# A change to a kernel

A Trainium2 kernel in raw Bass. Each change is traced through the code before it is run; then its result is given, and at the end why.

## The inputs

From the reference program:

~~~python
D_MODEL = 1024
BATCH = 1
SEQ = 512
DEPTH = 2
DEC_BATCH = 8
DEC_SEQ = 1
PAST_LEN = 4096
PAGE_SIZE = 128
F32 = jnp.float32
EPS = 1e-6
N_EVEN = (DEPTH + 1) // 2
N_ODD = DEPTH // 2
H_RET = 4
DK_RET = D_MODEL // 8
DV_RET = 2 * DK_RET
RET_CHUNK = 128
H_DIFF = 4
DH_DIFF = D_MODEL // 16
DV_DIFF = 2 * DH_DIFF
Q_BLOCK = 128
ROPE_THETA = 10000.0
RET_QK = H_RET * DK_RET
RET_V = H_RET * DV_RET
DIFF_QK = H_DIFF * 2 * DH_DIFF
DIFF_V = H_DIFF * DV_DIFF
EVEN_IN = 2 * RET_QK + 2 * RET_V + 2 * DIFF_QK + DIFF_V
EVEN_MIX = RET_V + DIFF_V
EVEN_SPLITS = (RET_QK, 2 * RET_QK, 2 * RET_QK + RET_V, 2 * RET_QK + 2 * RET_V,
               2 * RET_QK + 2 * RET_V + DIFF_QK, 2 * RET_QK + 2 * RET_V + 2 * DIFF_QK)
GMLP_E = 3 * D_MODEL
GMLP_GROUPS = 8
GMLP_CHUNK = 128
D_FF = 4 * D_MODEL
kernel_name = "hybrid_retention_diffattn_gmlp_decode_step"
~~~

The reference program's inputs, by name, type and shape:

~~~text
x_prompt: float32 [1, 512, 1024]
x_sample: float32 [8, 1, 1024]
state_ret: float32 [1, 8, 4, 128, 256]
cache_k: float32 [1, 320, 128, 4, 128]
cache_v: float32 [1, 320, 128, 4, 128]
page_table: int32 [8, 32]
rms_mix_g: float32 [2, 1024]
rms_ffn_g: float32 [2, 1024]
w_ffn_up: float32 [2, 1024, 4096]
w_ffn_down: float32 [2, 4096, 1024]
w_in_even: float32 [1, 1024, 4608]
w_out_even: float32 [1, 1536, 1024]
q_norm_g: float32 [1, 64]
k_norm_g: float32 [1, 64]
lam_q1: float32 [1, 64]
lam_k1: float32 [1, 64]
lam_q2: float32 [1, 64]
lam_k2: float32 [1, 64]
subln_g: float32 [1, 128]
w_in_odd: float32 [1, 1024, 6144]
ln_v_g: float32 [1, 3072]
ln_v_b: float32 [1, 3072]
w_s: float32 [1, 8, 128, 128]
b_s: float32 [1, 8, 128]
w_out_odd: float32 [1, 3072, 1024]
~~~

## The kernel

This version passes the check below. Parts that the changes do not touch are left out, as marked.

~~~python
import math
from contextlib import ExitStack
import concourse.bass as bass
import numpy as np
from concourse import mybir
DT = mybir.dt
F32, F32R, I32 = DT.float32, DT.float32r, DT.int32
ACT = mybir.ActivationFunctionType
ALU = mybir.AluOpType
AXX = mybir.AxisListType.X
P = 128
D = 1024
SEQ = 512
NS = 8
T = SEQ + NS
HALF = T // 2
KD = D // P
NT = SEQ // P
D_FF, E_G = 4096, 3072
PAST, PAGE = 4096, 128
NPAGES = PAST // PAGE
EPS = 1e-6
H = 4
DKR, DVR = 128, 256
DH = 64
# ... lines 26 to 28 left out
KC, CW = 4, 256
AHEAD = 3
N_IN, N_V = 18, 12
IN_COLS = ([3072 + CW * i for i in range(6)] + [CW * i for i in range(4)]
           + [c + CW * h for h in range(H) for c in (1024, 2048)])
PHASES = {}
def _phases():
    at = 0
# ... lines 37 to 40 left out
        PHASES[name] = (at, groups, macros)
# ... lines 42 to 46 left out
MID = ["up00", "up01", "u0", "u1", "up10", "up11"]
MID0 = {n: 2 * sum(PHASES[m][2] for m in MID[:i]) for i, n in enumerate(MID)}
GP = 2
# ... lines 50 to 56 stand in the diff
def kv_step(j):
    out = []
    if j < NG:
# ... lines 60 to 67 stand in the diff
        out.append(("soft3", j // GPS - 1))
    v = j - LAG
    if v >= 0:
# ... lines 71 to 76 stand in the diff
    for m in ROPED:
# ... lines 78 to 85 stand in the diff
        if 2 <= i < len(UNITS) + 2:
            after[at].append(("dB", i - 2))
        if 1 <= i < len(UNITS) + 1:
# ... lines 89 to 93 left out
    for h in range(H):
        line = [(11 + 2 * h, t) for t in range(NT + 1)] + [(12 + 2 * h, 0)]
        for i, at in enumerate(line):
            if i >= 2:
                after[at].append(("rC", h, i - 2))
            if 1 <= i < NT + 1:
                after[at].append(("rB", h, i - 1))
# ... lines 101 to 111 stand in the diff
    return after
AFTER = plan()
ORDER = [s for m in range(N_IN + 1) for t in range(NT + 1) for s in AFTER[m, t]]
TURN_FILL = {s: i for i, s in enumerate([s for s in ORDER if s[0] in ("turn", "dB")])}
OUT_FILL = {s: i for i, s in enumerate([s for s in ORDER if s[0] in ("qb", "snew", "dB", "rB", "pvT")])}
def constants():
    f = np.float32
    i = np.arange(P)
    ident = np.eye(P, dtype=f)
    causal = np.greater_equal(i[None, :], i[:, None]).astype(f)
# ... lines 122 to 128 stand in the diff
    g = np.array(GAMMA, np.float64)
    xi = np.ones((P, NT + 1, H))
# ... lines 131 to 141 stand in the diff
def wait(eng, sem, value):
    if isinstance(value, int) and value <= 0:
        return
    eng.wait_ge(sem, value)
# ... lines 146 to 163 left out
class Chain:
    def __init__(self, eng, sem):
        self.eng, self.sem, self.n = eng, sem, 0
    def __call__(self, ins):
        self.n += 1
        ins.then_inc(self.sem, 1)
        self.eng.wait_ge(self.sem, self.n)
class Chunk:
    def __init__(self, first, per, i, off):
        self.n = first + off + per * i
        self.slot = (first + off) % 4
        self.landed = 16 * ((first + off) // 2 + 1) + 8 * per * i
# ... lines 176 to 182 stand in the diff
            def __init__(self, start, end=None):
                self.at, self.end = (start + 31) & ~31, end or LIMIT
            def __call__(self, name, shape, dt=F32):
                tile = nc.alloc_sbuf_tensor_at(name, shape, dt, offset=self.at)
                self.at = (self.at + 4 * int(np.prod(shape[1:])) + 31) & ~31
                assert self.at <= self.end + 31, (name, self.at - self.end)
                return tile
        r = Region(nc.sbuf_base)
# ... lines 191 to 197 stand in the diff
        xg_hi = r("xg_hi", [P, KD, T], F32R)
        xg_lo = r("xg_lo", [P, KD, T], F32R)
        ones = r("ones", [P, P])
# ... lines 201 to 208 left out
        rstdB = r("rstdB", [P, T])
        sq = r("sq", [P, 2, T])
        sqsum = r("sqsum", [P, T])
# ... lines 212 to 224 stand in the diff
        rkn = r("rkn", [P, NT, 512])
        pq = r("pq", [P, 2, 512])
        aT = r("aT", [P, 512])
        over1 = r.at
        qT = r("qT", [P, H, SEQ])
        kT = r("kT", [P, H, SEQ])
        dvn = r("dvn", [P, NT, 512])
        over2 = r.at
# ... lines 233 to 244 stand in the diff
        vst = r("vst", [81, P])
        r = Region(over1, over2)
        ro = r("ro", [P, NT, 1024])
# ... lines 248 to 263 left out
        OTs, pn, zp, vTs, snw = (tiny[:, 64 * i:64 * i + 64] for i in range(5))
        rr = tiny[:, 320:340]
        mxm, nmx, zz, rz, rsd, mv = (tiny[:, 340 + 2 * i:342 + 2 * i] for i in range(6))
        dn4, so4, so4r = tiny[:, 352:356], tiny[0:NS, 356:360], tiny[0:NS, 360:364]
# ... lines 268 to 274 stand in the diff
        tmp2 = r("tmp2", [P, 2, T])
        bst5 = r("bst5", [P, 5, N_V, 6])
        sTs = r("sTs", [P, 24, NS])
# ... lines 278 to 291 left out
        wsr = r("wsr", [P, 8, P])
# ... lines 293 to 298 left out
        ps = ctx.enter_context(nc.psum_tensor("ps", [P, 8, 512], F32))
        NAT, PV, PAIR, TURN, OUT = (0, 1), (2, 3), (4, 5), 6, 7
# ... lines 301 to 304 left out
        def sem(name):
            return ctx.enter_context(nc.semaphore(name))
        const_loaded, x_loaded, vec_loaded, row_loaded, pt_loaded = (
            sem(n) for n in ("const_loaded", "x_loaded", "vec_loaded", "row_loaded", "pt_loaded"))
        raw_loaded = [sem(f"raw_loaded{i}") for i in range(2)]
        hi_made, lo_made, chunk_multiplied = sem("hi_made"), sem("lo_made"), sem("chunk_multiplied")
        xg_hi_made, xg_lo_made = sem("xg_hi_made"), sem("xg_lo_made")
        nat_ready, nat_read, acc_read = sem("nat_ready"), sem("nat_read"), sem("acc_read")
        sq_made, sq_summed = sem("sq_made"), sem("sq_summed")
        stat_ready, root_made, rstd_made = sem("stat_ready"), sem("root_made"), sem("rstd_made")
        mid_made, mid_hi_made, mid_lo_made, gelu_made = (
            sem(n) for n in ("mid_made", "mid_hi_made", "mid_lo_made", "gelu_made"))
        pro_turned, pro_copied, pro_root, pro_set = (sem(n) for n in ("pro_turned", "pro_copied", "pro_root", "pro_set"))
        lam_sums, lam_exps, lam_made = sem("lam_sums"), sem("lam_exps"), sem("lam_made")
        act_chain, dve_chain = sem("act_chain"), sem("dve_chain")
        turn_ready, turn_read, out_ready, out_read, pair_ready = (
            sem(n) for n in ("turn_ready", "turn_read", "out_ready", "out_read", "pair_ready"))
# ... lines 322 to 327 stand in the diff
        row_max, all_max, shifted, exped, o_copied, snew_rows = (
            sem(n) for n in ("row_max", "all_max", "shifted", "exped", "o_copied", "snew_rows"))
        d_max, d_exp, d_mixed, d_sq, d_ss, d_root, d_done = (
            sem(n) for n in ("d_max", "d_exp", "d_mixed", "d_sq", "d_ss", "d_root", "d_done"))
        r_masked, r_state, r_stats, r_root, r_done, ret_stored = (
            sem(n) for n in ("r_masked", "r_state", "r_stats", "r_root", "r_done", "ret_stored"))
        s_zeroed, s_turned, s_placed, k_masked, outer_ready, state_made, s_out = (
            sem(n) for n in ("s_zeroed", "s_turned", "s_placed", "k_masked", "outer_ready", "state_made", "s_out"))
        s0_loaded = [sem(f"s0_loaded{i}") for i in range(2)]
        s0_stored = [sem(f"s0_stored{i}") for i in range(2)]
        so_stats, so_root, so_done = sem("so_stats"), sem("so_root"), sem("so_done")
        f_z, f_squared, f_ss, f_root, f_done = (sem(n) for n in ("f_z", "f_squared", "f_ss", "f_root", "f_done"))
        mix_ready, mix_hi, mix_lo = sem("mix_ready"), sem("mix_hi"), sem("mix_lo")
# ... lines 341 to 343 left out
        ein_ready, ein_read, lnrow_used, gate_loaded, lnb_loaded = (
            sem(n) for n in ("ein_ready", "ein_read", "lnrow_used", "gate_loaded", "lnb_loaded"))
        y_turned, y_copied, stored = sem("y_turned"), sem("y_copied"), sem("stored")
        SCALE = float(DH) ** -0.5
# ... lines 348 to 357 left out
        def lo(dve, c):
            if isinstance(c.n, int) and c.n >= CHUNKS:
                return
            dve.wait_ge(hi_made, c.n + 1)
            dve.tensor_tensor(w_lo[:, c.slot], raw[:, c.slot % 2], w_hi[:, c.slot].bitcast(F32),
                              ALU.subtract).then_inc(lo_made, 1)
        def multiplied(name, mac):
            c0, groups, _ = PHASES[name]
# ... lines 366 to 368 left out
        def _(sp):
            sp.dma_start(cst[:, :], consts).then_inc(const_loaded, 16)
            for row, v in ((0, rms_mix_g), (16, rms_ffn_g), (32, ln_v_g), (56, ln_v_b), (80, subln_g)):
                n = int(np.prod(v.shape)) // P
                sp.dma_start(vst[row:row + n, :], v.rearrange("l (k p) -> (l k) p", p=P)).then_inc(vec_loaded, 16)
            sp.dma_start(xss[:, :], xs_dram).then_inc(x_loaded, 16)
            sp.dma_start(xst[:, :, :], x_prompt[0].rearrange("(t p) d -> p t d", p=P)).then_inc(x_loaded, 16)
            def chunk_in(c, w, g, at):
# ... lines 377 to 385 stand in the diff
                    for mm in range(per):
                        for g in range(groups):
                            chunk_in(Chunk(c0, groups * per, i, groups * mm + g), w, g, CW * per * i + CW * mm)
                repeat(sp, macros // per, step, first=1)
            def mlp(layer):
                for h in range(2):
                    stream(f"up{layer}{h}", w_ffn_up[layer][:, 2048 * h:2048 * h + 2048], 2)
                    stream(f"dn{layer}{h}", w_ffn_down[layer][2048 * h:2048 * h + 2048, :], 2)
            stream("oe", w_out_even[0], 4)
            mlp(0)
            stream("v", w_in_odd[0][:, E_G:2 * E_G], 2)
            for h in range(2):
                stream(f"u{h}", w_in_odd[0][:, 1536 * h:1536 * h + 1536], 2)
                stream(f"oo{h}", w_out_odd[0][1536 * h:1536 * h + 1536, :], 4)
            mlp(1)
# ... lines 401 to 408 stand in the diff
                sp.wait_ge(s0_stored[i], 16 * NS // 2)
        @block.gpsimd
        def _(pool):
            pool.memset(ones[:, :], 1.0).then_inc(pro_set, 1)
            pool.dma_start(ptb[:, :], page_table.rearrange("s n -> (s n)").unsqueeze(0)).then_inc(pt_loaded, 16)
            pool.dma_start(sug[:, :], subln_g[0].partition_broadcast(P)).then_inc(row_loaded, 16)
            for i, v in enumerate((q_norm_g, k_norm_g)):
# ... lines 416 to 439 stand in the diff
                if n == 0:
                    wait(pool, stat_ready, e - 1)
                    pool.tensor_copy(sqsum[:, :], sq[:, k % 2, :]).then_inc(sq_summed, 1)
                else:
                    pool.wait_ge(sq_summed, k)
                    pool.tensor_tensor(sqsum[:, :], sqsum[:, :], sq[:, k % 2, :], ALU.add).then_inc(sq_summed, 1)
# ... lines 446 to 465 left out
            def gate(half):
                name = f"u{half}"
                def make(b, n):
                    pool.wait_ge(gelu_made, n + (MID0[name] - MID0["u0"] + 1))
                    wait(pool, mid_lo_made, n + (MID0[name] - 1))
# ... lines 471 to 478 left out
            pool.wait_ge(ret_stored, 16 * H)
            for n in range(KD):
                add_square(1, n)
# ... lines 482 to 488 stand in the diff
                           ).then_inc(gate_loaded, 16)
            pool.dma_start(lnrow[:, :], ln_v_g[0].partition_broadcast(NS)).then_inc(gate_loaded, 16)
            pool.wait_ge(lnrow_used, 1)
# ... lines 492 to 498 left out
        def _(act):
# ... lines 500 to 519 left out
            act.activation(rootN, ssN, ACT.Sqrt, scale=1.0 / D, bias=EPS).then_inc(pro_root, 1)
            act.wait_ge(lam_sums, 1)
            act.activation(lamv[:, 2:4], lamv[:, 0:2], ACT.Exp).then_inc(lam_exps, 1)
            def evacuate(m, t):
# ... lines 524 to 529 left out
                func = ACT.Copy
                if m in ROPED:
                    i = ROPED.index(m)
# ... lines 533 to 539 stand in the diff
                    dst = dvn[:, t, cols] if t < NT else svs[:, cols]
                else:
                    h, gate = (m - 10) // 2, (m - 10) % 2
                    cols = slice(DVR * h, DVR * h + DVR)
                    if gate:
                        func = ACT.Silu
                        if t < NT:
                            wait(act, r_done, NT * (h - 1) + t + 1)
                        dst = sg[:, t, :] if t < NT else srg[:, cols]
                    else:
# ... lines 550 to 559 left out
                        dst = rv[:, 1 - h % 2, t, :] if t < NT else srv[:, cols]
                act.activation(dst, src, func, scale=rstdN[rows, t:t + 1]).then_inc(nat_read, 1)
            def act_step(step):
                kind, i = step[0], step[1] if len(step) > 1 else None
                if kind == "rope" and i < 4:
                    n = ROPED.index(i)
                    act.wait_ge(nat_read, 5 * (i + 1))
                    wait(act, roped, n)
                    act.activation(swp[:, :, :], stg[:, n % 3], ACT.Square).then_inc(rope_squared, 1)
                    act.wait_ge(rope_summed, n + 1)
                    act.activation(rr, rr, ACT.Sqrt, scale=1.0 / DH, bias=EPS).then_inc(rope_rooted, 1)
                elif kind == "turn":
                    hh = step[2]
                    act.wait_ge(turn_ready, TURN_FILL[step] + 1)
                    dst = {0: qT, 2: kT, 6: rqT, 8: rkT}[i & ~1][:, 2 * (i % 2) + hh, :]
                    act.activation(dst, ps[:, TURN, :], ACT.Copy).then_inc(turn_read, 1)
                    if i in (2, 3) and hh == 1:
# ... lines 577 to 583 stand in the diff
                elif kind == "qb":
                    wait(act, k_scored, GPS * (i - 1))
                    act.wait_ge(out_ready, OUT_FILL[step] + 1)
                    act.activation(Qb[:, i % 2, :], ps[:, OUT, :], ACT.Copy).then_inc(out_read, 1)
                elif kind == "snew":
                    act.wait_ge(out_ready, OUT_FILL[step] + 1)
# ... lines 590 to 601 stand in the diff
                    q = UNITS[i][0]
                    nk = P * (q + 1)
                    act.wait_ge(d_max, i + 1)
                    if i:
                        act.wait_ge(turn_ready, TURN_FILL["dB", i - 1] + 1)
                    for m in range(2):
                        e = act.activation(pq[:, m, 0:nk], ps[:, PAIR[m], 0:nk], ACT.Exp, bias=nmx[:, m:m + 1],
                                           scale=SCALE, accum_out=zz[:, m:m + 1])
# ... lines 610 to 724 left out
            c0, _, macros = PHASES["v"]
            def v_step(i):
                for mm in range(2):
# ... lines 728 to 732 left out
                    for t in range(NT + 1):
                        if t < NT:
                            act.wait_ge(nat_ready, NT * mac + (NT * N_IN + t + 1))
# ... lines 736 to 738 left out
                        dst = vn[:, t, span(CW * mac, CW)] if t < NT else vs[:, span(CW * mac, CW)]
                        act.activation(dst, ps[rows, t, 0:CW], ACT.Gelu, scale=rstdN[rows, t:t + 1]).then_inc(nat_read, 1)
# ... lines 741 to 744 left out
            act.wait_ge(R_ready, 1)
            act.activation(RB[:, 0:4, :], ps[:, 7, :].rearrange("p (g t) -> p g t", g=4), ACT.Copy)
# ... lines 747 to 753 stand in the diff
            mlp(1, 3, None)
            for k in range(KD):
# ... lines 756 to 758 left out
            for i in range(2):
                act.wait_ge(y_turned, KD + 1 + i)
                act.activation(yss[:, 512 * i:512 * i + 512], ps[0:NS, 4 + i, :], ACT.Copy).then_inc(y_copied, 1)
        @block.vector
        def _(dve):
# ... lines 764 to 785 left out
            def rope_step(m):
# ... lines 787 to 817 left out
                chain(dve.tensor_tensor(xa[:, :, 1, :], xa[:, :, 1, :], sa[:, :, 1, :], ALU.add))
                if not diff:
                    dec = (C["xi"] if m < 8 else C["kd"]).rearrange("p (t h) -> p t h", h=H)[:, :, 2 * (m % 2):2 * (m % 2) + 2]
# ... lines 821 to 826 stand in the diff
                dve.tensor_copy(row[:, cols], x[0:NS, NT, :]).then_inc(roped, 1)
            def dve_step(step):
                kind, i = step[0], step[1] if len(step) > 1 else None
                if kind == "rope":
# ... lines 831 to 865 stand in the diff
                    for m in range(2):
                        last = dve.tensor_reduce(mxm[:, m:m + 1], ps[:, PAIR[m], 0:nk], AXX, ALU.max)
                    chain(last)
                    wait(dve, d_exp, i)
                    dve.tensor_scalar(nmx, mxm, -SCALE, None, ALU.mult).then_inc(d_max, 1)
# ... lines 871 to 896 left out
                    dve.tensor_tensor(scm[:, :], ps[:, PAIR[0], 0:P], C["causal"], ALU.mult).then_inc(r_masked, 1)
# ... lines 898 to 907 left out
                elif kind == "rB":
                    c = NT * step[1] + step[2]
                    dve.wait_ge(out_ready, OUT_FILL[step] + 1)
                    dve.tensor_copy(onat[:, :], ps[:, OUT, 0:DVR]).then_inc(out_read, 1)
                    dve.wait_ge(out_read, OUT_FILL[step] + 1)
                    chain(dve.bn_stats(bst, onat[:, :]))
                    wait(dve, r_root, c)
                    dve.bn_aggr(mv, bst).then_inc(r_stats, 1)
                elif kind == "rC":
# ... lines 917 to 920 left out
                    out = ro[:, n, DVR * h:DVR * h + DVR]
                    chain(dve.tensor_scalar(out, onat[:, :], mv[:, 0:1], rsd[:, 1:2], ALU.subtract, ALU.mult))
# ... lines 923 to 935 stand in the diff
            def mask_keys(s):
                wait(dve, outer_ready, s - 1)
                dve.tensor_scalar(kmask[:, s % 2, :], srk, ident[0:NS, s:s + 1], None, ALU.mult).then_inc(k_masked, 1)
# ... lines 939 to 1019 left out
            def expand(name, gelu, e=None):
                c0, groups, macros = PHASES[name]
                def step(i):
                    for mm in range(2):
# ... lines 1024 to 1029 left out
                        for b in range(2):
                            n = 4 * i + 2 * mm + b
                            wait(dve, mid_made, n + (MID0[name] - 1))
# ... lines 1033 to 1038 left out
                repeat(dve, macros // 2, step, first=1)
            def mlp(layer, e, following):
                expand(f"up{layer}0", False, e)
# ... lines 1042 to 1047 stand in the diff
            def v_step(i):
                for mm in range(2):
                    splits(c0, 4, i, 2 * mm)
# ... lines 1051 to 1054 left out
                    for t in range(NT + 1):
                        dve.wait_ge(nat_read, 5 * mac + (5 * N_IN + t + 1))
# ... lines 1057 to 1072 left out
            dve.wait_ge(v_root, 1)
            chain(dve.reciprocal(lnr, lnr))
            for t in range(NT):
# ... lines 1076 to 1082 stand in the diff
            dve.wait_ge(R_copied, 1)
            def gate_block(c):
                g = c // 3
# ... lines 1086 to 1089 left out
                dve.scalar_tensor_tensor(blk, ps[:, 1 + c % 4, :].rearrange("p (t c) -> p t c", t=NT),
                                         vecs[:, LG + c:LG + c + 1], tb[:, c % 2, :].unsqueeze(1).broadcast_to([P, NT, P]),
                                         ALU.mult, ALU.add).then_inc(ein_read, 1)
# ... lines 1093 to 1106 left out
        def _(pe):
# ... lines 1108 to 1122 left out
            def natural(m_chunks, t, bank):
                tok = slice(P * t, P * t + (P if t < NT else NS))
                out = ps[0:P if t < NT else NS, bank, 0:CW]
                for g in range(2):
                    for k in range(KC):
                        kk, slot = KC * g + k, m_chunks[g].slot
# ... lines 1129 to 1136 left out
            def pe_step(step):
                kind, i = step[0], step[1] if len(step) > 1 else None
# ... lines 1139 to 1146 left out
                elif kind == "qb":
                    pe.wait_ge(roped, 2)
                    wait(pe, out_read, OUT_FILL[step])
                    pe.matmul(ps[:, OUT, :], ident[0:NS, i:i + 1].broadcast_to([NS, P]), sqs, start=True, stop=True
                              ).then_inc(out_ready, 1)
                elif kind == "snew":
                    pe.wait_ge(snew_rows, 1)
                    wait(pe, out_read, OUT_FILL[step])
                    pe.matmul(ps[:, OUT, 0:64], ones[0:NS, :], sexp, start=True, stop=True).then_inc(out_ready, 1)
# ... lines 1156 to 1174 stand in the diff
                    q, h = UNITS[i]
                    nk = P * (q + 1)
                    if i == 0:
                        pe.wait_ge(turn_read, TURN_FILL["turn", 3, 1] + 1)
                    wait(pe, d_exp, i)
                    for m in range(2):
                        rows, out = slice(DH * m, DH * m + DH), ps[:, PAIR[m], 0:nk]
                        pe.matmul(out, qT[rows, h, P * q:P * q + P], kT[rows, h, 0:nk], start=True, stop=False,
                                  skip_group_check=True)
                        last = pe.matmul(ps[:, PAIR[m], nk - P:nk], ident, C["hide"], start=False, stop=True,
                                         skip_group_check=True)
# ... lines 1186 to 1273 left out
            def wide(name, per, src_hi, src_lo, ready, counts, e=None, first=1):
                c0, groups, macros = PHASES[name]
                def step(i):
                    for mm in range(per):
                        s = mm % 2
                        wait(pe, acc_read, 2 * per * i + (BLOCK0[name] + 2 * mm - 2))
                        for g in range(groups):
# ... lines 1281 to 1283 left out
                            for blk in range(2):
                                for k in range(KC):
                                    for hf in range(2):
                                        tok = slice(HALF * hf, HALF * hf + HALF)
                                        out = ps[:, 4 * s + 2 * blk + hf, 0:HALF]
                                        kk, cols = KC * g + k, slice(P * blk, P * blk + P)
# ... lines 1290 to 1293 left out
                                        mm_ = pe.matmul(out, wl, xh, start=False, stop=kk == KC * groups - 1,
                                                        skip_group_check=True)
# ... lines 1296 to 1301 left out
            def squares(e):
                pe.wait_ge(sq_summed, KD * e)
                pe.wait_ge(acc_read, BLOCK0[{1: "up00", 2: "u0", 3: "up10"}[e]])
                if e == 2:
                    for t in range(NT + 1):
                        rows = P if t < NT else NS
                        pe.matmul(ps[0:rows, 5, t:t + 1], sqsum[:, P * t:P * t + rows], ones[:, 0:1], start=True, stop=True,
                                  skip_group_check=True)
# ... lines 1310 to 1320 left out
            c0, _, macros = PHASES["v"]
            def v_step(i):
                for mm in range(2):
                    mac = 2 * i + mm
                    cs = [Chunk(c0, 4, i, 2 * mm + g) for g in range(2)]
                    pe.wait_ge(lo_made, cs[1].n + 1)
                    for t in range(NT + 1):
                        if isinstance(mac, int) and mac == 0:
                            pe.wait_ge(xg_lo_made, KD * 3)
                            pe.wait_ge(acc_read, BLOCK0["u0"])
                        else:
                            pe.wait_ge(nat_read, 5 * mac + (5 * N_IN - 5 + t + 1))
                        natural(cs, t, t)
                        if isinstance(mac, int) and mac == 0 and t == 1:
# ... lines 1335 to 1341 stand in the diff
            pe.wait_ge(ws_masked, 1)
            pe.wait_ge(nat_read, 5 * (N_IN + N_V))
            for g in range(8):
# ... lines 1345 to 1348 left out
            for c in range(24):
                wait(pe, ein_read, c - 3)
# ... lines 1351 to 1355 left out
            for c in range(24):
                last = pe.matmul(ps[:, 5, NS * c:NS * c + NS], vs[:, P * c:P * c + P], dg[:, c // 3, :], start=True, stop=True,
                                 skip_group_check=True)
# ... lines 1359 to 1377 left out
_INS = ["x_prompt", "x_sample", "state_ret", "cache_k", "cache_v", "page_table", "rms_mix_g", "rms_ffn_g", "w_ffn_up",
        "w_ffn_down", "w_in_even", "w_out_even", "q_norm_g", "k_norm_g", "lam_q1", "lam_k1", "lam_q2", "lam_k2", "subln_g",
        "w_in_odd", "ln_v_g", "ln_v_b", "w_s", "b_s", "w_out_odd"]
# ... lines 1381 to 1387 stand in the diff
        arrays[f"in_{name}"] = a
# ... lines 1389 to 1394 stand in the diff
~~~

## The check

Each version is built for the chip and then run in the instruction-level simulator with its race detector on. The run must end, and the outputs must be finite and agree with the reference within bounds. A version can fail by a data race, a semaphore race, a deadlock, NaN or inf, wrong values, a read of memory that it has not written, or a refusal by the build. The simulator fills memory that was never written with NaN and refuses most reads of bytes that still belong to an earlier tile. The race detector takes semaphore waits and drains, with what follows from them, as order. Queue order serves between TensorE's matmuls and transposes, except in the row-tile case below; on another engine it does not order a compute instruction's write after an earlier compute instruction's read, whatever the distance. It also counts as data races, when nothing orders them, two engines on one PSUM bank and 32-partition quadrant, reads included; two matmuls from different row tiles of one tiling mode into one bank and quadrant; and two Pool instructions in which different Q7 cores both read or both write the same 16 partitions, the cores being counted from each operand's start partition. A wait on an engine's compute instruction covers its earlier compute instructions. Most reads of SBUF or PSUM bytes last written under another tensor's name are refused, padding included.

## Change 1, to the kernel above

~~~diff
--- before.py
+++ after.py
@@ -50,7 +50,7 @@
 GPS = NPAGES // GP
 NG = NS * GPS
 LAG = GPS + 2
-KSLOTS, VSLOTS = 2, 2
+KSLOTS, VSLOTS = 3, 3
 STEPS = NG + LAG
 ROPED = (0, 1, 2, 3, 6, 7, 8, 9)
 UNITS = [(q, h) for q in range(NT) for h in range(H)]
@@ -60,8 +60,8 @@
         out.append(("K", j))
         if (j + 1) % GPS == 0:
             out.append(("soft1", j // GPS))
-            if j // GPS + 2 < NS:
-                out.append(("qb", j // GPS + 2))
+        if j >= GPS and j % GPS == 4 and j // GPS + 1 < NS:
+            out.append(("qb", j // GPS + 1))
     if j >= GPS and j % GPS == 0 and j // GPS <= NS:
         out.append(("soft2", j // GPS - 1))
     if j >= GPS and j % GPS == 1 and j // GPS <= NS:
@@ -71,6 +71,8 @@
         out.append(("V", v))
         if (v + 1) % GPS == 0:
             out.append(("pvT", v // GPS))
+    if 0 <= v + 1 < NG:
+        out.append(("split", v + 1))
     return out
 def plan():
     after = {(m, t): [] for m in range(N_IN + 1) for t in range(NT + 1)}
@@ -78,8 +80,8 @@
         after[m + 1, 0].append(("rope", m))
         after[m + 2, 0].append(("turn", m, 0))
         after[m + 2, 1].append(("turn", m, 1))
-    after[3, 1].append(("qb", 0))
-    after[3, 2].append(("qb", 1))
+    after[2, 3].append(("qb", 0))
+    after[2, 4].append(("qb", 1))
     after[4, 1].append(("snew",))
     slots = [(m, t) for m in range(6, 11) for t in range(NT + 1)]
     for i, at in enumerate(slots):
@@ -101,11 +103,12 @@
             if i < NT:
                 after[at].append(("rA", h, i))
     step = 0
-    for m in range(4, N_IN):
+    for m in range(3, N_IN):
         for t in range(NT + 1):
             for _ in range(2):
-                after[m, t] += kv_step(step)
-                step += 1
+                if step < STEPS:
+                    after[m, t] += kv_step(step)
+                    step += 1
     while step < STEPS:
         after[N_IN, NT] += kv_step(step)
         step += 1
@@ -122,7 +125,7 @@
     hide = np.where(i[None, :] > i[:, None], f(-1e30), f(0)).astype(f)
     pos = np.concatenate([np.arange(SEQ), np.full(P, PAST)]).astype(f)
     def tables(d):
-        inv = (f(1.0) / np.power(f(10000.0), np.arange(0, d, 2, dtype=f) / f(d)).astype(f)).astype(f)
+        inv = (f(1.0) / np.power(10000.0, np.arange(0, d, 2) / d).astype(f)).astype(f)
         ang = (pos[:, None] * inv[None, :]).astype(f)
         return tuple(fn(ang).astype(f).reshape(NT + 1, P, d // 2).transpose(1, 0, 2).reshape(P, -1)
                      for fn in (np.cos, np.sin))
@@ -131,11 +134,12 @@
     kd = np.full((P, NT + 1, H), DKR ** -0.5)
     xi[:, :NT] = (g[None, :] ** (i[:, None] + 1.0))[:, None]
     kd[:, :NT] *= (g[None, :] ** -(i[:, None] + 1.0))[:, None]
-    parts = [ident, causal, hide, *tables(DKR), *tables(DH), xi.reshape(P, -1).astype(f), kd.reshape(P, -1).astype(f)]
+    fold = np.equal(i[:, None] % NS, np.arange(NS)[None, :]).astype(f)
+    parts = [ident, causal, hide, fold, *tables(DKR), *tables(DH), xi.reshape(P, -1).astype(f), kd.reshape(P, -1).astype(f)]
     return np.concatenate(parts, axis=1).astype(f)
 CONST_AT = {}
 NCONST = 0
-for _n, _w in (("ident", P), ("causal", P), ("hide", P), ("cosr", 5 * 64), ("sinr", 5 * 64), ("cosd", 5 * 32),
+for _n, _w in (("ident", P), ("causal", P), ("hide", P), ("fold", NS), ("cosr", 5 * 64), ("sinr", 5 * 64), ("cosd", 5 * 32),
                ("sind", 5 * 32), ("xi", 20), ("kd", 20)):
     CONST_AT[_n] = (NCONST, _w)
     NCONST += _w
@@ -176,7 +180,7 @@
 def build(nc, x_prompt, x_sample, state_ret, cache_k, cache_v, page_table, rms_mix_g, rms_ffn_g, w_ffn_up, w_ffn_down,
           w_in_even, w_out_even, q_norm_g, k_norm_g, lam_q1, lam_k1, lam_q2, lam_k2, subln_g, w_in_odd, ln_v_g,
           ln_v_b, w_s, b_s, w_out_odd, consts,
-          y_prompt, y_sample, ret_prompt, ret_sample, k_prompt, v_prompt, k_sample, v_sample, gv_sample):
+          y_prompt, y_sample, ret_prompt, ret_sample, k_prompt, v_prompt, k_sample, v_sample, gv_sample, x_kept):
     with ExitStack() as ctx:
         LIMIT = nc.sbuf_usable_end
         class Region:
@@ -191,7 +195,9 @@
         cst = r("cst", [P, NCONST])
         C = {n: cst[:, a:a + w] for n, (a, w) in CONST_AT.items()}
         ident = C["ident"]
+        x_at = r.at
         xT = r("xT", [P, KD, T])
+        x_end = r.at
         raw = r("raw", [P, 2, KC, CW])
         w_hi = r("w_hi", [P, 4, KC, CW], F32R)
         w_lo = r("w_lo", [P, 4, KC, CW], F32R)
@@ -212,13 +218,15 @@
         base = r.at
         r = Region(shared, base)
         swp = r("swp", [P, 5, CW])
-        osb = r("osb", [NS, 512])
+        osb = r("osb", [2 * NS, 512])
         gqk = r("gqk", [P, 2, DH])
         sug = r("sug", [P, P])
         r = Region(base)
-        kbuf = r("kbuf", [P, KSLOTS, GP, 512])
-        vbuf = r("vbuf", [P, VSLOTS, GP, 512])
-        Sc = r("Sc", [P, 3, NPAGES + 1, 8])
+        vat = r.at + (KSLOTS - 1) * GP * 2048
+        kbuf = [r(f"kbuf{i}", [P, GP, 512]) for i in range(KSLOTS - 1)]
+        vbuf = [r(f"vbuf{i}", [P, GP, 512]) for i in range(VSLOTS - 1)]
+        Sc = r("Sc", [P, 2, NPAGES + 1, 8])
+        Ps = r("Ps", [P, 2, NPAGES, 2 * NS], F32R)
         Qb = r("Qb", [P, 2, 512])
         rqT = r("rqT", [P, H, SEQ])
         rkT = r("rkT", [P, H, SEQ])
@@ -233,12 +241,21 @@
         stg = r("stg", [P, 3, 5, CW])
         r.at = over2 + 4 * 4096
         end2 = r.at
-        smp = r("smp", [NS, 5, 512])
-        sqs, sks, svs, srq, srk = (smp[:, i, :] for i in range(5))
-        tiny = r("tiny", [P, 560])
+        smp = r("smp", [NS, 4, 512])
+        sqs, sks, svs, srq = (smp[:, i, :] for i in range(4))
+        srk = sks
+        tiny = r("tiny", [P, 490])
         doN = r("doN", [P, NT, 512])
         srg = r("srg", [NS, 1024])
         ptb = r("ptb", [1, NS * NPAGES], I32)
+        r = Region(x_at, x_end)
+        kbuf.append(r(f"kbuf{KSLOTS - 1}", [P, GP, 512]))
+        vbuf.append(r(f"vbuf{VSLOTS - 1}", [P, GP, 512]))
+        v_hi = r("v_hi", [P, 2, GP, 512], F32R)
+        r = Region(vat)
+        v_lo = [r(f"v_lo{i}", [P, GP, 512], F32R) for i in range(VSLOTS - 1)]
+        r = Region(x_at + GP * 2048, x_end)
+        v_lo.append(r(f"v_lo{VSLOTS - 1}", [P, GP, 512], F32R))
         r = Region(over1, over2)
         xst = r("xst", [P, NT, D])
         xss = r("xss", [NS, D])
@@ -268,7 +285,7 @@
         bst, bso, mvo = tiny[:, 364:370], tiny[0:NS, 370:394], tiny[0:NS, 394:402]
         mx8, mxa = tiny[:, 402:410], tiny[:, 410:418]
         snat, sexp = tiny[0:NS, 418:426], tiny[0:NS, 426:490]
-        zi = tiny[:, 490:554]
+        zi = tiny[:, 426:490]
         fo, fq, fr = snw[:, 0:32], snw[:, 32:64], zp[:, 0:32]
         r = Region(base)
         tmp1 = r("tmp1", [P, 2, T])
@@ -322,6 +339,8 @@
         k_loaded = [sem(f"k_loaded{i}") for i in range(KSLOTS)]
         v_loaded = [sem(f"v_loaded{i}") for i in range(VSLOTS)]
         k_scored, v_used = sem("k_scored"), sem("v_used")
+        v_hi_made, v_lo_made, p_hi_made, p_lo_made = (sem(n) for n in ("v_hi_made", "v_lo_made", "p_hi_made", "p_lo_made"))
+        x_saved, x_back = sem("x_saved"), sem("x_back")
         rope_squared, rope_summed, rope_rooted, roped = (
             sem(n) for n in ("rope_squared", "rope_summed", "rope_rooted", "roped"))
         k_stored, v_stored = sem("k_stored"), sem("v_stored")
@@ -377,9 +396,45 @@
                 wait(sp, lo_made, c.n - 1)
                 rows = w.rearrange("(g k p) n -> g p k n", k=KC, p=P)[g]
                 sp.dma_start(raw[:, c.slot % 2], rows[:, :, span(at, CW)]).then_inc(raw_loaded[c.slot % 2], 16)
-            for m, col in enumerate(IN_COLS):
-                for g in range(2):
-                    chunk_in(Chunk(0, 0, 0, 2 * m + g), w_in_even[0], g, col)
+            def page(dst, cache, s, n, done):
+                at = s * NPAGES + n
+                pg = sp.value_load(ptb[0:1, at:at + 1], min_val=0, max_val=cache.shape[1] - 1)
+                sp.dma_start(dst, cache[0][bass.ds(pg, 1)].rearrange("a t h d -> (a t) (h d)")).then_inc(done, 16)
+            def keys_in(j):
+                wait(sp, k_scored, j - KSLOTS + 1)
+                for i in range(GP):
+                    page(kbuf[j % KSLOTS][:, i, :], cache_k, j // GPS, GP * (j % GPS) + i, k_loaded[j % KSLOTS])
+            def values_in(v):
+                wait(sp, v_used, v - VSLOTS + 1)
+                for i in range(GP):
+                    page(vbuf[v % VSLOTS][:, i, :], cache_v, v // GPS, GP * (v % GPS) + i, v_loaded[v % VSLOTS])
+            def in_chunk(c):
+                if c < 2 * N_IN:
+                    chunk_in(Chunk(0, 0, 0, c), w_in_even[0], c % 2, IN_COLS[c // 2])
+            for c in range(AHEAD + 2):
+                in_chunk(c)
+            sp.wait_ge(pro_copied, 10)
+            sp.dma_start(x_kept, xT[:, :, :]).then_inc(x_saved, 16)
+            sp.wait_ge(pt_loaded, 16)
+            for j in range(KSLOTS - 1):
+                keys_in(j)
+            sp.wait_ge(xg_lo_made, KD)
+            sp.wait_ge(x_saved, 16)
+            keys_in(KSLOTS - 1)
+            for v in range(VSLOTS):
+                values_in(v)
+            for m in range(N_IN + 1):
+                in_chunk(2 * m + AHEAD + 2)
+                for t in range(NT + 1):
+                    for step in AFTER[m, t]:
+                        if step[0] == "K" and step[1] + KSLOTS < NG:
+                            keys_in(step[1] + KSLOTS)
+                        if step[0] == "V" and step[1] + VSLOTS < NG:
+                            values_in(step[1] + VSLOTS)
+                in_chunk(2 * m + AHEAD + 3)
+            sp.wait_ge(v_used, NG)
+            sp.wait_ge(k_scored, NG)
+            sp.dma_start(xT[:, :, :], x_kept).then_inc(x_back, 16)
             def stream(name, w, per):
                 c0, groups, macros = PHASES[name]
                 def step(i):
@@ -401,8 +456,8 @@
             sp.wait_ge(y_copied, 10)
             sp.dma_start(y_prompt[0].rearrange("(t p) d -> p t d", p=P), yst[:, :, :]).then_inc(stored, 16)
             sp.dma_start(y_sample.rearrange("s l d -> s (l d)"), yss[:, :]).then_inc(stored, 16)
-            sp.wait_ge(stored, 16 * 5)
-            sp.wait_ge(k_stored, 32)
+            sp.wait_ge(stored, 16 * 4)
+            sp.wait_ge(k_stored, 48)
             sp.wait_ge(v_stored, 16)
             sp.wait_ge(ret_stored, 16 * H)
             for i in range(2):
@@ -416,24 +471,21 @@
                 pool.dma_start(gqk[:, i, :], v[0].partition_broadcast(P)).then_inc(row_loaded, 16)
             for i, v in enumerate((lam_q1, lam_q2, lam_k1, lam_k2)):
                 pool.dma_start(pq[:, 0, DH * i:DH * i + DH], v[0].partition_broadcast(P)).then_inc(row_loaded, 16)
-            pool.wait_ge(pt_loaded, 16)
-            def page(dst, cache, s, n, done):
-                at = s * NPAGES + n
-                pg = pool.value_load(ptb[0:1, at:at + 1], min_val=0, max_val=cache.shape[1] - 1)
-                pool.dma_start(dst, cache[0][bass.ds(pg, 1)].rearrange("a t h d -> (a t) (h d)")).then_inc(done, 16)
-            for j in range(STEPS):
-                if j < NG:
-                    wait(pool, k_scored, j - KSLOTS + 1)
-                    for i in range(GP):
-                        page(kbuf[:, j % KSLOTS, i, :], cache_k, j // GPS, GP * (j % GPS) + i, k_loaded[j % KSLOTS])
-                if j >= GPS and j % GPS == 0 and j // GPS <= NS:
-                    pool.wait_ge(row_max, j // GPS)
-                    pool.partition_all_reduce(mxa, mx8, P, bass.bass_isa.ReduceOp.max).then_inc(all_max, 1)
-                v = j - LAG + 1
-                if 0 <= v < NG:
-                    wait(pool, v_used, v - VSLOTS + 1)
-                    for i in range(GP):
-                        page(vbuf[:, v % VSLOTS, i, :], cache_v, v // GPS, GP * (v % GPS) + i, v_loaded[v % VSLOTS])
+            pool.wait_ge(lo_made, AHEAD)
+            for m in range(N_IN + 1):
+                if m < N_IN:
+                    lo(pool, Chunk(0, 0, 0, 2 * m + AHEAD))
+                for t in range(NT + 1):
+                    for kind, i, *_ in [s + (0,) for s in AFTER[m, t]]:
+                        if kind == "soft1":
+                            pool.wait_ge(row_max, i + 1)
+                            pool.partition_all_reduce(mxa, mx8, P, bass.bass_isa.ReduceOp.max).then_inc(all_max, 1)
+                        elif kind == "split":
+                            pool.wait_ge(v_hi_made, i + 1)
+                            pool.tensor_tensor(v_lo[i % VSLOTS][:, :, :], vbuf[i % VSLOTS][:, :, :],
+                                               v_hi[:, i % 2].bitcast(F32), ALU.subtract).then_inc(v_lo_made, 1)
+                if m < N_IN:
+                    lo(pool, Chunk(0, 0, 0, 2 * m + 1 + AHEAD))
             def add_square(e, n):
                 k = KD * (e - 1) + n
                 pool.wait_ge(sq_made, k + 1)
@@ -482,7 +534,8 @@
             mlp(0)
             for n in range(KD):
                 add_square(2, n)
-            pool.dma_start(wsr[:, :, :], w_s[0].rearrange("g t s -> t g s")).then_inc(gate_loaded, 16)
+            for g in (0, 4):
+                pool.dma_start(wsr[:, g:g + 4, :], w_s[0, g:g + 4].rearrange("g t s -> t g s")).then_inc(gate_loaded, 16)
             pool.dma_start(bsB[:, :, :].rearrange("p g t -> p (g t)"),
                            b_s[0].rearrange("g t -> (g t)").partition_broadcast(P)).then_inc(gate_loaded, 16)
             pool.dma_start(w00[:, :], w_s[0][:, 0, 0].partition_broadcast(NS), allow_slow_non_contiguous=True
@@ -533,7 +586,7 @@
                     if t == 0 and i >= 3:
                         act.wait_ge(turn_ready, TURN_FILL["turn", ROPED[i - 3], 1] + 1)
                         if ROPED[i - 3] in (2, 3):
-                            act.wait_ge(k_stored, 32)
+                            act.wait_ge(k_stored, 48)
                     dst = stg[rows, i % 3, t, :]
                 elif m in (4, 5):
                     cols = slice(CW * (m - 4), CW * (m - 4) + CW)
@@ -577,7 +630,7 @@
                         act.dma_start(k_prompt[0, 0].rearrange("(t p) h d -> p t (h d)", p=P)[:, :, CW * (i - 2):CW * (i - 1)],
                                       stg[:, i % 3, 0:NT, :]).then_inc(k_stored, 16)
                     if i == 3 and hh == 1:
-                        act.dma_start(k_sample[0].rearrange("s l h d -> s (l h d)"), sks).then_inc(stored, 16)
+                        act.dma_start(k_sample[0].rearrange("s l h d -> s (l h d)"), sks).then_inc(k_stored, 16)
                     if i == 6 and hh == 0:
                         act.dma_start(v_prompt[0, 0].rearrange("(t p) h d -> p t (h d)", p=P), dvn[:, :, :]).then_inc(v_stored, 16)
                         act.dma_start(v_sample[0].rearrange("s l h d -> s (l h d)"), svs).then_inc(stored, 16)
@@ -590,12 +643,20 @@
                     act.activation(snw, ps[:, OUT, 0:64], ACT.Copy).then_inc(out_read, 1)
                 elif kind == "soft2":
                     act.wait_ge(shifted, i + 1)
-                    act.activation(Sc[:, i % 3], Sc[:, i % 3], ACT.Exp, scale=SCALE).then_inc(exped, 1)
+                    act.activation(Sc[:, i % 2], Sc[:, i % 2], ACT.Exp, scale=SCALE).then_inc(exped, 1)
+                elif kind == "soft3":
+                    act.wait_ge(exped, i + 1)
+                    wait(act, v_used, GPS * (i - 1))
+                    act.activation(Ps[:, i % 2, :, 0:NS], Sc[:, i % 2, 0:NPAGES, :], ACT.Copy).then_inc(p_hi_made, 1)
+                elif kind == "split":
+                    act.wait_ge(v_loaded[i % VSLOTS], 16 * GP * (i // VSLOTS + 1))
+                    wait(act, v_used, i - 1)
+                    act.activation(v_hi[:, i % 2], vbuf[i % VSLOTS][:, :, :], ACT.Copy).then_inc(v_hi_made, 1)
                 elif kind == "pvT":
                     act.wait_ge(v_used, GPS * (i + 1))
                     if i:
                         act.wait_ge(out_ready, OUT_FILL["pvT", i - 1] + 1)
-                    act.activation(osb[:, :], ps[0:NS, PV[i % 2], :], ACT.Copy).then_inc(o_copied, 1)
+                    act.activation(osb[:, :], ps[0:2 * NS, PV[i % 2], :], ACT.Copy).then_inc(o_copied, 1)
                     act.wait_ge(out_ready, OUT_FILL[step] + 1)
                     act.activation(OTs[:, 8 * i:8 * i + 8], ps[:, OUT, 0:8], ACT.Copy).then_inc(out_read, 1)
                 elif kind == "dE":
@@ -747,7 +808,7 @@
             act.activation(RB[:, 4:8, :], ps[:, 0, :].rearrange("p (g t) -> p g t", g=4), ACT.Copy).then_inc(R_copied, 1)
             act.wait_ge(vs_done, 1)
             act.dma_start(gv_sample[0].rearrange("s l e -> s (l e)"), vs[:, :]).then_inc(stored, 16)
-            act.wait_ge(stored, 48)
+            act.wait_ge(stored, 32)
             for h in range(2):
                 expand(f"u{h}", True, g_hi)
                 project(f"oo{h}", 4, 3 if h else None)
@@ -821,6 +882,8 @@
                     x4 = x.rearrange("p t (h c) -> p t h c", h=2)
                     chain(dve.tensor_tensor(x4, x4, dec.unsqueeze(3).broadcast_to([P, 5, 2, DKR]), ALU.mult))
                 cols = slice(CW * (m % 2), CW * (m % 2) + CW)
+                if m == 8:
+                    dve.wait_ge(k_stored, 48)
                 if m >= 8:
                     dve.tensor_copy(rkn[:, :, cols], x[:, 0:NT, :])
                 row = {0: sqs, 2: sks, 6: srq, 8: srk}[m & ~1]
@@ -831,35 +894,38 @@
                     rope_step(i)
                 elif kind == "snew":
                     dve.wait_ge(roped, 4)
-                    chain(dve.tensor_tensor(osb[:, :], sqs, sks, ALU.mult))
-                    chain(dve.tensor_reduce(snat, osb[:, :].rearrange("p (a b) -> p a b", b=DH), AXX, ALU.add))
+                    chain(dve.tensor_tensor(osb[0:NS, :], sqs, sks, ALU.mult))
+                    chain(dve.tensor_reduce(snat, osb[0:NS, :].rearrange("p (a b) -> p a b", b=DH), AXX, ALU.add))
                     dve.tensor_tensor(sexp.rearrange("p (s c) -> p s c", s=NS), snat.unsqueeze(1).broadcast_to([NS, NS, 8]),
                                       ident[0:NS, 0:NS].unsqueeze(2).broadcast_to([NS, NS, 8]), ALU.mult).then_inc(snew_rows, 1)
                 elif kind == "K":
                     s, g, slot = i // GPS, i % GPS, i % KSLOTS
                     if g == 0:
                         dve.wait_ge(out_read, OUT_FILL["qb", s] + 1)
-                        wait(dve, v_used, GPS * (s - 2))
+                        wait(dve, p_lo_made, s - 1)
                     dve.wait_ge(k_loaded[slot], 16 * GP * (i // KSLOTS + 1))
-                    kk = kbuf[:, slot]
+                    kk = kbuf[slot][:, :, :]
                     chain(dve.tensor_tensor(kk, kk, Qb[:, s % 2, :].unsqueeze(1).broadcast_to([P, GP, 512]), ALU.mult))
-                    dve.tensor_reduce(Sc[:, s % 3, GP * g:GP * g + GP, :].rearrange("p a b -> p (a b)"),
+                    dve.tensor_reduce(Sc[:, s % 2, GP * g:GP * g + GP, :].rearrange("p a b -> p (a b)"),
                                       kk.rearrange("p a (b c) -> p (a b) c", c=DH), AXX, ALU.add).then_inc(k_scored, 1)
                 elif kind == "soft1":
                     dve.wait_ge(k_scored, GPS * (i + 1))
                     dve.wait_ge(out_read, OUT_FILL["snew",] + 1)
-                    chain(dve.tensor_copy(Sc[:, i % 3, NPAGES, :], snw[:, 8 * i:8 * i + 8]))
+                    chain(dve.tensor_copy(Sc[:, i % 2, NPAGES, :], snw[:, 8 * i:8 * i + 8]))
                     wait(dve, all_max, i)
-                    dve.tensor_reduce(mx8, Sc[:, i % 3].rearrange("p n c -> p c n"), AXX, ALU.max).then_inc(row_max, 1)
+                    dve.tensor_reduce(mx8, Sc[:, i % 2].rearrange("p n c -> p c n"), AXX, ALU.max).then_inc(row_max, 1)
                 elif kind == "soft2":
                     dve.wait_ge(all_max, i + 1)
-                    dve.tensor_tensor(Sc[:, i % 3], Sc[:, i % 3], mxa.unsqueeze(1).broadcast_to([P, NPAGES + 1, 8]),
+                    dve.tensor_tensor(Sc[:, i % 2], Sc[:, i % 2], mxa.unsqueeze(1).broadcast_to([P, NPAGES + 1, 8]),
                                       ALU.subtract).then_inc(shifted, 1)
                 elif kind == "soft3":
                     dve.wait_ge(exped, i + 1)
-                    dve.tensor_copy(pn[:, 8 * i:8 * i + 8], Sc[:, i % 3, NPAGES, :])
-                    chain(dve.tensor_reduce(zp[:, 8 * i:8 * i + 8], Sc[:, i % 3, 0:NPAGES, :].rearrange("p n c -> p c n"),
-                                            AXX, ALU.add))
+                    dve.tensor_copy(pn[:, 8 * i:8 * i + 8], Sc[:, i % 2, NPAGES, :])
+                    dve.tensor_reduce(zp[:, 8 * i:8 * i + 8], Sc[:, i % 2, 0:NPAGES, :].rearrange("p n c -> p c n"),
+                                      AXX, ALU.add)
+                    dve.wait_ge(p_hi_made, i + 1)
+                    dve.tensor_tensor(Ps[:, i % 2, :, NS:2 * NS], Sc[:, i % 2, 0:NPAGES, :],
+                                      Ps[:, i % 2, :, 0:NS].bitcast(F32), ALU.subtract).then_inc(p_lo_made, 1)
                 elif kind == "dA":
                     nk = P * (UNITS[i][0] + 1)
                     dve.wait_ge(pair_ready, i + 1)
@@ -923,13 +989,9 @@
                     dve.wait_ge(nat_read, 5 * (11 + 2 * h) + n + 1)
                     dve.tensor_tensor(out, out, sg[:, n, :], ALU.mult).then_inc(r_done, 1)
             for m in range(N_IN + 1):
-                if m < N_IN:
-                    lo(dve, Chunk(0, 0, 0, 2 * m + AHEAD))
                 for t in range(NT + 1):
                     for step in AFTER[m, t]:
                         dve_step(step)
-                if m < N_IN:
-                    lo(dve, Chunk(0, 0, 0, 2 * m + 1 + AHEAD))
             dve.wait_ge(v_used, NG)
             dve.wait_ge(r_done, NT * H)
             dve.memset(qTm[:, :, :], 0.0).then_inc(s_zeroed, 1)
@@ -1042,6 +1104,8 @@
                 project(f"dn{layer}0", 2)
                 expand(f"up{layer}1", False)
                 project(f"dn{layer}1", 2, following)
+            dve.wait_ge(lo_made, 2 * N_IN + AHEAD)
+            dve.wait_ge(x_back, 16)
             project("oe", 4, 1)
             mlp(0, 1, 2)
             c0, _, macros = PHASES["v"]
@@ -1076,7 +1140,7 @@
                 dve.tensor_scalar(vn[:, t, :], vn[:, t, :], mvN[:, 2 * t:2 * t + 1], lnr[:, t:t + 1], ALU.subtract, ALU.mult
                                   ).then_inc(v_normed, 1)
             chain(dve.tensor_scalar(vs[:, :], vs[:, :], mvN[0:NS, 8:9], lnr[0:NS, 4:5], ALU.subtract, ALU.mult))
-            dve.wait_ge(gate_loaded, 16 * 4)
+            dve.wait_ge(gate_loaded, 16 * 5)
             dve.tensor_tensor(vs[:, :], vs[:, :], lnrow[:, :], ALU.mult).then_inc(lnrow_used, 1)
             chain(dve.tensor_tensor(dg[:, :, :], ident[0:NS, 0:NS].unsqueeze(1).broadcast_to([NS, 8, NS]),
                                     w00[:, :].unsqueeze(2).broadcast_to([NS, 8, NS]), ALU.mult))
@@ -1156,19 +1220,21 @@
                 elif kind == "V":
                     s, g, slot = i // GPS, i % GPS, i % VSLOTS
                     if g == 0:
-                        pe.wait_ge(exped, s + 1)
+                        pe.wait_ge(p_lo_made, s + 1)
                         wait(pe, o_copied, s - 1)
-                    pe.wait_ge(v_loaded[slot], 16 * GP * (i // VSLOTS + 1))
+                    pe.wait_ge(v_lo_made, i + 1)
                     for p in range(GP):
                         n = GP * g + p
-                        last = pe.matmul(ps[0:NS, PV[s % 2], :], Sc[:, s % 3, n, :], vbuf[:, slot, p, :],
-                                         start=n == 0, stop=n == NPAGES - 1)
+                        out, pp = ps[0:2 * NS, PV[s % 2], :], Ps[:, s % 2, n, :]
+                        pe.matmul(out, pp, v_hi[:, i % 2, p, :], start=n == 0, stop=False, skip_group_check=True)
+                        last = pe.matmul(out, pp, v_lo[slot][:, p, :], start=False, stop=n == NPAGES - 1,
+                                         skip_group_check=True)
                     last.then_inc(v_used, 1)
                 elif kind == "pvT":
                     pe.wait_ge(o_copied, i + 1)
                     wait(pe, out_read, OUT_FILL[step])
                     for h in range(H):
-                        last = pe.matmul(ps[:, OUT, 2 * h:2 * h + 2], osb[:, P * h:P * h + P], ident[0:NS, 2 * h:2 * h + 2],
+                        last = pe.matmul(ps[:, OUT, 2 * h:2 * h + 2], osb[:, P * h:P * h + P], C["fold"][0:2 * NS, 2 * h:2 * h + 2],
                                          start=True, stop=True)
                     last.then_inc(out_ready, 1)
                 elif kind == "dA":
@@ -1335,7 +1401,7 @@
                             squares(2)
             repeat(pe, macros // 2, v_step, first=1)
             pe.wait_ge(root_made, 2)
-            pe.wait_ge(gate_loaded, 16 * 4)
+            pe.wait_ge(gate_loaded, 16 * 5)
             for g in range(8):
                 last = turn(ps[:, 5 + g // 4, P * (g % 4):P * (g % 4) + P], wsr[:, g, :], P)
             last.then_inc(ws_turned, 1)
@@ -1381,7 +1447,7 @@
 def kernel(**inputs):
     import concourse.bacc as bacc
     from concourse.bass_utils import run_bass_kernel_spmd
-    nc = bacc.Bacc("TRN2", target_bir_lowering=False, num_devices=1, dynamic_dma_scratch_size=2048)
+    nc = bacc.Bacc("TRN2", target_bir_lowering=False, num_devices=1, dynamic_dma_scratch_size=1024)
     arrays, args = {}, []
     for name in _INS + ["consts"]:
         a = np.ascontiguousarray(inputs[name]) if name in inputs else constants()
@@ -1389,6 +1455,7 @@
         args.append(nc.dram_tensor(f"in_{name}", a.shape, mybir.dt.from_np(a.dtype), kind="ExternalInput").ap())
     for i, shape in enumerate(_OUTS):
         args.append(nc.dram_tensor(f"out_{i}", shape, F32, kind="ExternalOutput").ap())
+    args.append(nc.dram_tensor("x_kept", (P, KD, T), F32, kind="Internal").ap())
     build(nc, *args)
     r = run_bass_kernel_spmd(nc, [arrays], core_ids=[0])
     return tuple(r.results[0][f"out_{i}"] for i in range(len(_OUTS)))
~~~

### Trace

1. Hunks in order.
- KSLOTS and VSLOTS go from 2 to 3. `qb` moves to `j % GPS == 4`, and a new step `split` is emitted for v+1.
- `qb` 0 and 1 move to (2,3) and (2,4). The kv steps start at m=3 and are capped at STEPS.
- Constants: the `inv` rounding changes and `fold` is added, with its CONST_AT entry.
- Regions: kbuf, vbuf and v_lo become lists, slot 2 and v_hi lie over xT, Sc has 2 slots, Ps is new, srk = sks, tiny is 490 wide, and zi overlaps sexp.
- Semaphores: v_hi_made, v_lo_made, p_hi_made, p_lo_made, x_saved and x_back.
- SP: page loads, xT save and restore, and the weight chunks now interleaved with the page loads.
- Pool: loses the page loads, gains `lo` and `split`.
- ACT, DVE, PE: hi/lo splits of P and V, `k_stored` 48, `stored` lowered by 16, gate_loaded 5, `fold` in pvT.
- kernel(): scratch 1024 and an internal x_kept.

2. Schedule numbers. GPS = 32/2 = 16, NG = 8*16 = 128, LAG = 18, STEPS = 146. `for m in range(3, N_IN)` gives ten steps per m: m=3 holds steps 0..9, m=16 holds 130..139, m=17 holds 140..145. Step j holds V(j-18) and then split(j-17). split(0) is at j=17 (m=4), split(122) at j=139 (m=16), and split(123)..split(127) at j=140..144, all in m=17. V(127) is at j=145.

3. Regions. vat = r.at + 2*2*2048 is where vbuf0 starts, since kbuf0 and kbuf1 take 4096 bytes each. So v_lo[0] and v_lo[1] lie on vbuf0 and vbuf1. In the xT range, 4096 + 4096 + 8192 = 16384 bytes against 8*520*4 = 16640, so it fits. v_lo[2] starts at x_at+4096, which is vbuf[2]. Is a name misread? The DMA writes vbuf, ACT and Pool read vbuf, Pool writes v_lo, PE reads v_lo, and the next DMA writes vbuf whole after `v_used`. Closed. Growth of the tensors: Sc -1056, Ps +4096, smp -2048, tiny -280, fold +32, about 0.7 KiB net, against which the DMA scratch gives up 1 KiB; the limit cannot be formed from the printed lines.

4. xT reuse. Is xT overwritten before its last prologue read? `sp.wait_ge(xg_lo_made, KD)` and `sp.wait_ge(x_saved, 16)` stand before keys_in(2) and the values, so the lo products and the save are done; the producers of pro_copied are left out. The way back waits `v_used, NG` and `k_scored, NG`, and DVE waits `x_back` before project("oe"). The data order is sound, provided that those waits are met.

5. V path. ACT split(i) waits v_loaded and `v_used, i - 1`, which frees v_hi[i % 2]. Pool waits `v_hi_made, i + 1`, writes v_lo and raises v_lo_made. PE V(i) waits `v_lo_made, i + 1`. For i=0: split at j=17, V at j=18. For i=60: split at j=77, V at j=78. Producers come first in step order. The P path: soft3(s) at j=16(s+1)+2 stands before V(16s) in the same step, and `wait(dve, p_lo_made, s - 1)` covers the Sc slot. Sound.

6. SP weight chunks. The first loop loads 0..4, then each m loads 2m+5 and 2m+6, through `if c < 2 * N_IN`, so only chunks 0..35 come from this part. In m=15 `in_chunk(35)` is the last. Chunk 36 and later belong to `stream("oe", ...)`, issued only after the m loop and after `sp.wait_ge(v_used, NG)`. Chunk 4 waits lo_made 3 and chunk 5 waits lo_made 4, which Pool's first `lo` (chunk 3) gives.

7. Pool's `lo`. It runs `lo(pool, Chunk(0, 0, 0, 2 * m + AHEAD))` before the steps of m and `2 * m + 1 + AHEAD` after them, for m < 18. With AHEAD = 3: m=0 takes chunks 3 and 4, m=8 takes 19 and 20, m=16 takes 35 and 36, m=17 takes 37 and 38. Does `lo` return early for 36? Only for `c.n >= CHUNKS`. DVE's `dve.wait_ge(lo_made, 2 * N_IN + AHEAD)` = 39 shows that chunks 36..38 are meant to be split inside this loop.

8. Can lo(36) be met? It executes `wait_ge(hi_made, 37)`. The 37th hi needs chunk 36 in raw[0]: `landed` = 16*(36//2+1) = 304, while raw_loaded0 gets 18 increments of 16 = 288 from chunks 0..34. The body of ACT's hi step is left out, but a hi of chunk 36 has its data only from stream("oe"). So Pool stands at the end of m=16 until SP reaches that stream.

9. Can SP reach it? Pool has finished split(122) at most, since split(123) onwards comes after lo(36) in its queue. The Trainium skill gives each engine its own instruction stream, and a blocked wait holds what follows it there. So v_lo_made stops at 123. PE V(123) waits 124, and v_used stops at 123. SP's values_in(126) waits v_used 126-3+1 = 124, in m=17 of its own loop, so SP stops even before `sp.wait_ge(v_used, NG)` = 128. The ring is closed: Pool needs chunk 36 from SP, SP needs v_used from PE, PE needs v_lo_made from Pool. No semaphore elsewhere can fill these counts: the printed v_lo_made increment is Pool's alone. Earlier, with `lo` on DVE and the page loads on Pool, the SP stream for oe had no wait on v_used, so the same prefetch was harmless.

10. Remaining places. k_stored: two k_prompt stores and one k_sample give 48, waited in full, and DVE waits 48 before it rewrites srk = sks at m=8. `stored`: v_sample and gv give 32, plus two y stores 64 = 16*4. gate_loaded: the wsr load becomes two, so five. osb is written on 16 rows before pvT reads 16 with `fold`, which adds row r and r+8. Qb(2) at j=20 waits k_scored 16. PE `qb` 0 and 1 at (2,3) and (2,4) need roped 2, and rope(1) is at (2,0). Each closes.

11. Weighing. The cycle of steps 7 to 9 holds on every schedule, because it comes from queue order and counts and not from timing. No earlier race or illegal operand was found in the printed lines. The forecast is a hang near m=16/17 of the input projection, with Pool on hi_made 37, PE on v_lo_made 124 and SP on v_used 124.

Verdict before the run: it deadlocks (chance of passing: 4 in 100).

### Result

The version deadlocked.

~~~text
DeadlockException: Deadlock detected!
simulate(): machine quiescent with 51 timeline(s) still parked — deadlock:
  core 0 I-10453: parked on SemWait { wait: SyncWait { sync_type: semaphore, id: 105, ant_name: Some("raw_loaded0"), wait_mode: sem_ge_imm, wait_value: Some(304), wait_reg: None }, receive_overhead_ns: 8 }
  core 0 I-13236: parked on SemWait { wait: SyncWait { sync_type: semaphore, id: 135, ant_name: Some("out_ready"), wait_mode: sem_ge_imm, wait_value: Some(45), wait_reg: None }, receive_overhead_ns: 7 }
  core 0 I-17851: parked on SemWait { wait: SyncWait { sync_type: semaphore, id: 147, ant_name: Some("v_lo_made"), wait_mode: sem_ge_imm, wait_value: Some(124), wait_reg: None }, receive_overhead_ns: 29 }
[cut]
~~~

## Trying a fix

Steps 8 and 9 found the ring. `raw_loaded0` 304 is the wait for chunk 36, likely ACT's hi; `v_lo_made` 124 is PE's V(123). Since ACT likely also prefetches in this loop, deferring Pool's `lo` alone is insufficient: SP must load chunks 36 to 38 inside it.

~~~diff
--- before.py
+++ after.py
@@ -412,4 +412,7 @@
                 if c < 2 * N_IN:
                     chunk_in(Chunk(0, 0, 0, c), w_in_even[0], c % 2, IN_COLS[c // 2])
+                else:
+                    k, groups = c - 2 * N_IN, PHASES["oe"][1]
+                    chunk_in(Chunk(0, 0, 0, c), w_out_even[0], k % groups, CW * (k // groups))
             for c in range(AHEAD + 2):
                 in_chunk(c)
@@ -425,5 +428,6 @@
                 values_in(v)
             for m in range(N_IN + 1):
-                in_chunk(2 * m + AHEAD + 2)
+                if m < N_IN:
+                    in_chunk(2 * m + AHEAD + 2)
                 for t in range(NT + 1):
                     for step in AFTER[m, t]:
@@ -432,5 +436,6 @@
                         if step[0] == "V" and step[1] + VSLOTS < NG:
                             values_in(step[1] + VSLOTS)
-                in_chunk(2 * m + AHEAD + 3)
+                if m < N_IN:
+                    in_chunk(2 * m + AHEAD + 3)
             sp.wait_ge(v_used, NG)
             sp.wait_ge(k_scored, NG)
@@ -447,5 +452,6 @@
                     stream(f"up{layer}{h}", w_ffn_up[layer][:, 2048 * h:2048 * h + 2048], 2)
                     stream(f"dn{layer}{h}", w_ffn_down[layer][2048 * h:2048 * h + 2048, :], 2)
-            stream("oe", w_out_even[0], 4)
+            for c in range(2 * N_IN + AHEAD + 2, 2 * N_IN + PHASES["oe"][1] * PHASES["oe"][2]):
+                in_chunk(c)
             mlp(0)
             stream("v", w_in_odd[0][:, E_G:2 * E_G], 2)
~~~

SP now loads chunks 36 to 40 by the end of m=17, and chunk 40 waits only for `lo_made` 39, which Pool's loop gives. Stopping at m < N_IN keeps chunk 41 from waiting on DVE, which itself waits for `x_back`. The rest of oe follows in the same order, so counts stay equal. The risks are the left-out phase table and a fault in the xT reuse or the space that the hang hid. Chance of passing: 77 in 100.

The patched version passed the check.

The run confirms that loading 36 to 40 before the drain ends the hang; the patched version was not run on a chip. The patch cures the fault and gives up only the `stream` call for oe. "SP must load chunks 36 to 38" is too strong: ending both the hi and `lo` work at chunk 35 and taking the rest afterwards would also do. That ACT prefetches was guessed from left-out lines. The `m < N_IN` guards were not tested alone.

## Why change 1 failed

The rule that decides the case is the code's own counts: an unmet wait holds all that stands behind it in the same engine's queue. Before the change, the oe stream had no `v_used` wait ahead of it on SP, so the prefetch past the last input chunk always found its data.

A chip would hang too: the Trainium skill's page on debugging hangs names unsatisfiable semaphore waits as a cause.

The trace in hindsight. The forecast was right, and steps 6 to 9 decided it. Pool on `hi_made` 37 and SP on `v_used` 124 follow from the code; the printed part of the message does not show them. One detail of step 5 is false: under `j % GPS == 1`, soft3(s) stands at j=16(s+1)+1, one step before V(16s), not in the same step. The order it argues for still holds, and the forecast does not rest on it.

Step 8 left the hi body open, step 4 the producers of `pro_copied`, and step 7 inferred CHUNKS from DVE's wait for 39. The trace did not follow ACT, which likely waits for chunk 36 itself. The patched version passed with the accesses of steps 3, 5 and 10 unchanged, so the hang hid no second fault that the check reports.

To carry over. When loads are put behind waits for other work, and part of that work stands behind a consumer of those loads in one engine's queue, compare the last chunk that the consumer takes ahead of that work with the last chunk loaded before those waits. Here that was 37 against 35.
